# A change to a kernel

A Trainium2 kernel in raw Bass. Each change is traced through the code before it is run; then its result is given, and at the end why.

## The inputs

From the reference program:

~~~python
D_MODEL = 1024
BATCH = 1
SEQ = 512
DEPTH = 1
DEC_BATCH = 8
DEC_SEQ = 8
PAST_LEN = 2048
PAGE_SIZE = 128
SSM_WIDTH = D_MODEL // 2
SSM_GROUP = 16
SSM_GROUPS = SSM_WIDTH // SSM_GROUP
SSM_STATE = 64
DT_MIN = 0.001
DT_MAX = 0.1
SWA_HEADS = 8
SWA_KV_HEADS = 2
SWA_REP = SWA_HEADS // SWA_KV_HEADS
SWA_HEAD_DIM = 64
SWA_WIDTH = SWA_HEADS * SWA_HEAD_DIM
SWA_KV_WIDTH = SWA_KV_HEADS * SWA_HEAD_DIM
WINDOW = 128
REL_BUCKETS = 32
REL_MAX_DIST = 128
MEM_TOKENS = 256
MEM_HEADS = 4
MEM_HEAD_DIM = 128
MEM_WIDTH = MEM_HEADS * MEM_HEAD_DIM
N_BRANCHES = 3
IN_SPLITS = (SSM_WIDTH, SWA_WIDTH, SWA_KV_WIDTH, SWA_KV_WIDTH, MEM_WIDTH)
IN_COLS = sum(IN_SPLITS) + N_BRANCHES * D_MODEL
N_EXPERT_GROUPS = 4
EXPERTS_PER_GROUP = 8
N_EXPERTS = N_EXPERT_GROUPS * EXPERTS_PER_GROUP
TOP_K_IN_GROUP = 2
D_EXPERT = D_MODEL // 4
EPS = 1e-6
NEG_INF = -1e30
kernel_name = 'hybrid_s5_swa_sink_memx_hmoe_step'
~~~

The reference program's inputs, by name, type and shape:

~~~text
x_prompt: float32 [1, 512, 1024]
x_sample: float32 [8, 8, 1024]
cache_swa_k: float32 [1, 8, 128, 2, 64]
cache_swa_v: float32 [1, 8, 128, 2, 64]
state_ssm_re: float32 [1, 8, 32, 64]
state_ssm_im: float32 [1, 8, 32, 64]
cache_mem_k: float32 [1, 8, 256, 4, 128]
cache_mem_v: float32 [1, 8, 256, 4, 128]
mem_prompt: float32 [1, 256, 1024]
norm1_g: float32 [1, 1024]
w_in: float32 [1, 1024, 4864]
lam_re: float32 [1, 32, 64]
lam_im: float32 [1, 32, 64]
log_dt: float32 [1, 32]
bm_re: float32 [1, 32, 64, 16]
bm_im: float32 [1, 32, 64, 16]
cm_re: float32 [1, 32, 16, 64]
cm_im: float32 [1, 32, 16, 64]
d_skip: float32 [1, 512]
w_glu: float32 [1, 512, 512]
b_glu: float32 [1, 512]
sinks: float32 [1, 8]
rel_table: float32 [32, 8]
mem_norm_g: float32 [1, 1024]
w_mem_kv: float32 [1, 1024, 1024]
w_br_ssm: float32 [1, 512, 1024]
w_br_swa: float32 [1, 512, 1024]
w_br_mem: float32 [1, 512, 1024]
w_out: float32 [1, 1024, 1024]
norm2_g: float32 [1, 1024]
w_rg: float32 [1, 1024, 4]
b_rg: float32 [1, 4]
w_rexp: float32 [1, 1024, 32]
b_rexp: float32 [1, 32]
w_e_gate: float32 [1, 32, 1024, 256]
w_e_up: float32 [1, 32, 1024, 256]
w_e_down: float32 [1, 32, 256, 1024]
final_norm_g: float32 [1024]
~~~

## The kernel

This version passes the check below. Parts that the changes do not touch are left out, as marked.

~~~python
from contextlib import ExitStack
import concourse.bass as bass
from concourse import mybir
F32 = mybir.dt.float32
U32 = mybir.dt.uint32
I32 = mybir.dt.int32
ALU = mybir.AluOpType
ACT = mybir.ActivationFunctionType
AX = mybir.AxisListType.X
P = 128
D = 1024
KT = D // P
NP_, NB, NQ = 512, 8, 8
T = NP_ + NB * NQ
TT = 5
ROWS = [128, 128, 128, 128, 64]
TH = T // 2
G, CH, ST = 32, 16, 64
L = 8
NC = T // L
# ... lines 21 to 24 left out
NE, DE = 32, 256
PAIRS = 2 * T
RB = 64
OVER = 20
BLK = NE + OVER
NPAIR, NPAIR_ALL = NE // 2, BLK // 2
NOROW = 4096
# ... lines 32 to 34 left out
EPS = 1e-6
TWO_PI_A, TWO_PI_B, TWO_PI_C = 6.28125, 0.0019354820251464844, -1.7484555314695172e-07
MAGIC = 12582912.0
O_W = 0
O_X = 8192
O_TH = 12800
O_Z = 17408
O_O = 19712
O_H = O_Z
O_Q = 24320
# ... lines 45 to 49 left out
O_ONE = 31488
O_SM = 31616
O_PW = 32640
# ... lines 53 to 61 left out
A_VT, A_Y, A_UC, A_TAIL = O_A, O_A + 4096, O_A + 8704, O_A + 12800
A_US = A_TAIL
A_KS = A_TAIL + 2560
A_S = A_TAIL
# ... lines 66 to 77 left out
M_G2, M_GF, M_WR, M_BR = O_TH, O_TH + 1024, O_TH + 2048, O_TH + 2336
M_R = O_TH + 2372
M_XG, M_XGT = 22528, 24576
M_THE, M_HID, M_HT, M_YO = 26624, 27136, 27648, 28160
M_IDX = 30208
M_JUNK = O_PW
# ... lines 84 to 87 left out
def plan_chunks():
    chunks = []
    for first, end in ((0, NPAIR), (NPAIR, NPAIR_ALL)):
        for i in range(first, end + 1):
            chunks += [("gu", i, h, x) for h in range(2) for x in range(2)] if i < end else []
            chunks += [("d", i - 1, 0, x) for x in range(2)] if i > first else []
    return chunks
# ... lines 95 to 112 stand in the diff
    jobs += [f"q{m}" for m in range(4)] + [f"K{i}" for i in range(8)]
    jobs += [f"VT{i}" for i in range(4)] + [f"U{i}" for i in range(4)] + [f"B{i}" for i in range(4)]
    jobs += [f"g0{d}" for d in range(8)] + [f"qm{m}" for m in range(4)] + [f"Y{i}" for i in range(4)]
    jobs += [f"g{j}" for j in range(EARLY)]
# ... lines 117 to 119 left out
    jobs += ["S0"]
    for i in range(n + 1):
        jobs += [f"S{i + 1}"] if i + 1 < n else []
        jobs += [f"O{i - 1}"] if i >= 1 else []
# ... lines 124 to 131 stand in the diff
PIECES += [f"p{j}" for j in range(EARLY)]
for _j in range(EARLY, 16):
    PIECES += [f"p{_j}"] + ([f"g{_j + 3}a", f"g{_j + 3}b"] if _j + 3 < 16 else [])
# ... lines 135 to 145 left out
def build(nc, small, ssm, h0, xT, x, memT, wstream, wexp, bias, sbias, skT, sv, mkT, mv, cache_k, cache_v,
          const, rows, wr, out_y, out_kvp, out_mem, out_sk, out_sv, out_ssm):
    u_d = nc.dram_tensor("u_rows", [T, 512], F32)
    k_d = nc.dram_tensor("k_pad", [G, CH, 240], F32)
# ... lines 150 to 156 stand in the diff
            for i, (start, end) in enumerate(REGIONS):
                tensors.append(stack.enter_context(nc.sbuf_tensor(f"{name}{i}", [P, end - start], dtype)))
        return tensors
    sb = regions("sb", F32)
    with ExitStack() as ctx:
        def sem(name):
            return ctx.enter_context(nc.semaphore(name))
        ps = [ctx.enter_context(nc.psum_tensor(f"ps{i}", [P, 1024], F32)) for i in range(4)]
        def view(tensors, off, dims, p0=0, pn=P):
# ... lines 166 to 170 left out
        def at(off, *dims, p0=0, pn=P):
            return view(sb, off, dims, p0, pn)
        def pat(i, off, *dims, p0=0, pn=P):
            return bass.AP(ps[i], p0 * 1024 + off, [[1024, pn]] + [[s, n] for s, n in dims])
        ident = at(O_ID, (1, 128))
        ps_ready = sem("ps_ready")
        ps_free = [sem(f"ps_free{i}") for i in range(4)]
        vec_step, act_step, pool_step = sem("vec_step"), sem("act_step"), sem("pool_step")
# ... lines 179 to 185 stand in the diff
        exp_ssm, trig, ang_ready, par_ready = sem("exp_ssm"), sem("trig"), sem("ang_ready"), sem("par_ready")
        zero_set, y_built, vt_built = sem("zero_set"), sem("y_built"), sem("vt_built")
        ks_sb, vt_sb, ug_sb, b_sb = sem("ks_sb"), sem("vt_sb"), sem("ug_sb"), sem("b_sb")
        scan, scanned = sem("scan"), sem("scanned")
        yc_sb, gelu_in, gelu_th, zc_ready, z_sb = sem("yc_sb"), sem("gelu_in"), sem("gelu_th"), sem("zc_ready"), sem("z_sb")
        qm_sb, memn, memsq, mkv_sb, kmT_sb, thg_sb, zz_ready = (sem(n) for n in (
            "qm_sb", "memn", "memsq", "mkv_sb", "kmT_sb", "thg_sb", "zz_ready"))
        qz_ready, qzs_ready = sem("qz_ready"), sem("qzs_ready")
        stat_ready, exp_ready, p_ready, pt_ready, o_sb = (sem(n) for n in (
# ... lines 195 to 205 stand in the diff
        y_ld = [sem(f"y_ld{i}") for i in range(TT)]
        ew_ready = [sem(f"ew_ready{i}") for i in range(NSLOT)]
        ew_used = sem("ew_used")
        xg_ready = [sem(f"xg_ready{i}") for i in range(2)]
        y_sent = [sem(f"y_sent{i}") for i in range(2)]
        xt_ps, xT_sb, gu_ps, th_ready, hid_ready, hT_ps, hT_sb, y_ps, y_copied = (
            sem(n) for n in ("xt_ps", "xT_sb", "gu_ps", "th_ready", "hid_ready", "hT_ps", "hT_sb", "y_ps", "y_copied"))
        ssf, y_sum, y_done = sem("ssf"), sem("y_sum"), sem("y_done")
        out_st = sem("out_st")
        block = ctx.enter_context(nc.Block())
        def pair(job):
            return J[job] % 4
        def filled(eng, job):
            eng.wait_ge(ps_ready, J[job] + 1)
        def free_count(job):
            return J[job] // 4 + 1
        def wait_pos(eng, sem_, count):
            if count > 0:
                eng.wait_ge(sem_, count)
# ... lines 225 to 231 stand in the diff
                self.eng, self.step, self.count, self.last = eng, step, {}, None
            def do(self, ins, to=None, value=None):
                to = self.step if to is None else to
                ins.then_inc(to, 1)
                self.count[id(to)] = self.count.get(id(to), 0) + 1
                self.last = (to, self.count[id(to)] if value is None else value)
            def free(self, ins, job):
                self.do(ins, ps_free[pair(job)], free_count(job))
            def settle(self):
                self.eng.wait_ge(*self.last)
        @block.sync
        def _(sp):
            sp.wait_ge(ld["xT1"], 16)
            for s in range(RING):
                sp.dma_start(at(O_W + s * WB, (1, WB)), wstream[s]).then_inc(w_ready[s], 16)
            with sp.Fori(1, NBLOCKS // RING) as r:
                for s in range(RING):
                    sp.wait_ge(w_used, r * RING + (s + 1 - RING))
# ... lines 250 to 278 left out
        def _(pe):
            blocks_taken = [0]
            def take(job):
                if J[job] >= 4:
                    pe.wait_ge(ps_free[pair(job)], J[job] // 4)
            def weights():
                b = blocks_taken[0]
                blocks_taken[0] += 1
                pe.wait_ge(w_ready[b % RING], 16 * (b // RING + 1))
                return O_W + (b % RING) * WB
            owed = []
# ... lines 290 to 293 left out
            def mm(*a, **kw):
                return signed(nc.tensor.matmul(*a, **kw))
# ... lines 296 to 305 left out
            def rows_of(job, off, w, wn, n, src, t, kts=KT, wstep=None, srcw=T):
                wstep = wn if wstep is None else wstep
                R = ROWS[t]
                for kt in range(kts):
                    if job == "u0" and off == 0:
                        pe.wait_ge(xn_ready, kt + 1)
                    last = mm(pat(pair(job), off, (1, n), pn=R), at(src + kt * srcw + t * 128, (1, R)),
                              at(w + kt * wstep, (1, n)), start=(kt == 0), stop=(kt == kts - 1))
                return last
# ... lines 315 to 394 left out
            for i in range(4):
                take(f"Y{i}")
                for n in range(8):
                    g = 8 * i + n
                    dst = pat(pair(f"Y{i}"), n * 128, (1, 128), pn=NC)
# ... lines 400 to 498 left out
            def outputs(n):
# ... lines 500 to 515 left out
                elif kind == "ws":
                    pe.wait_ge(ld["svn"], 16)
                    pe.wait_ge(svn_ready, 16)
                    for kv in range(2):
                        for bb in range(NB):
                            dst = pat(p, kv * 256 + bb * 32, (1, 32), pn=64)
                            col = (kv * 2 + bb // 4) * 128 + (bb % 4) * 32
# ... lines 523 to 546 left out
            def piece(name):
# ... lines 548 to 557 left out
                else:
                    src = {"c": O_Z, "p": O_O + n // 8 * 2304}[kind]
# ... lines 560 to 583 left out
                    piece(q)
                if n < n_units:
                    turn(n)
# ... lines 587 to 598 stand in the diff
                take(f"x2T{t}")
                for kt in range(KT):
# ... lines 601 to 629 stand in the diff
                return SLOTS_E[n % NSLOT]
            def turn_rows(i):
                pe.wait_ge(xg_ready[i % 2], 16 * (i // 2 + 1))
# ... lines 633 to 681 left out
            def pairs(i0, i1):
                turn_rows(i0)
                for i in range(i0, i1):
                    body(i, first=(i == i0), last=(i == i1 - 1))
                turn_hidden(i1 - 1)
# ... lines 687 to 692 stand in the diff
            c = Chain(act, act_step)
            fn = nc.scalar.activation
            for i in range(2):
                act.dma_start(at(O_X + i * 4 * T, (1, 4 * T)), xT[:, i * 4 * T:(i + 1) * 4 * T]).then_inc(ld[f"xT{i}"], 16)
            act.dma_start(at(O_SM, (1, N_SMALL)), small).then_inc(ld["small"], 16)
            act.dma_start(at(O_TH, (1, 2048)), ssm).then_inc(ld["ssm"], 16)
            act.dma_start(at(O_ID, (1, 128)), const[:, 0:128]).then_inc(ld["const"], 16)
            act.wait_ge(ld["small"], 16)
            fn(at(O_SM + S_T, (1, 32)), at(O_SM + S_LD, (1, 32)), ACT.Exp).then_inc(exp_ssm, 1)
            for i in range(2):
                act.wait_ge(ld[f"xT{i}"], 16)
                fn(at(A_Y + i * 4 * T, (1, 4 * T)), at(O_X + i * 4 * T, (1, 4 * T)), ACT.Square).then_inc(x_sq, 1)
            act.wait_ge(ang_ready, 1)
            fn(at(O_SM + S_T + 32, (1, 32)), at(O_SM + S_T + 64, (1, 32)), ACT.Exp).then_inc(exp_ssm, 1)
            fn(at(O_SM + S_T + 96, (1, 64)), at(O_SM + S_T + 160, (1, 64)), ACT.Sin).then_inc(trig, 1)
            roots = [0]
            def root(ap):
                roots[0] += 1
                act.wait_ge(ms_ready, roots[0])
                fn(ap, ap, ACT.Sqrt).then_inc(root_ready, 1)
# ... lines 713 to 718 left out
            for t in range(TT):
                R = ROWS[t]
                copy_out(f"u{t}", at(A_US + t * 512, (1, 512), pn=R), pat(pair(f"u{t}"), 0, (1, 512), pn=R), u_sb)
            for t in range(TT):
                R = ROWS[t]
# ... lines 724 to 742 left out
            def early_gate(j):
                job = f"g{j}"
                filled(act, job)
                c.free(fn(at(O_UG + j * T, (TH, 2), (1, TH)), pat(pair(job), 0, (512, 2), (1, TH)), ACT.Tanh, scale=0.5), job)
            for i in range(4):
# ... lines 748 to 750 left out
                fn(at(A_GL + (i % 2) * 1024, (1, 1024), pn=NC), at(A_GL + (i % 2) * 1024, (1, 1024), pn=NC), ACT.Tanh,
                   scale=0.7978845608028654).then_inc(gelu_th, 1)
# ... lines 753 to 774 left out
            for m in range(4):
                filled(act, f"G{m}")
                c.free(fn(at(A_THG + m * T, (TH, 2), (1, TH)), pat(pair(f"G{m}"), 0, (512, 2), (1, TH)), ACT.Tanh, scale=0.5,
                          bias=at(O_SM + S_BG + m, (1, 1))), f"G{m}")
# ... lines 779 to 782 left out
            def exponentials(n):
# ... lines 784 to 788 left out
                if kind in ("w", "ws"):
                    keys = 136 if kind == "ws" else (256 if a else 128)
                    for m in range(4):
                        fn(at(sc + m * 256, (1, keys)), at(sc + m * 256, (1, keys)), ACT.Exp,
                           bias=at(stat(n, 1) + m, (1, 1)), accum_out=at(stat(n, 3) + m, (1, 1)))
                    fn(at(stat(n, 4), (1, 4)), at(stat(n, 2), (1, 4)), ACT.Exp).then_inc(exp_ready, 1)
                else:
                    for m in range(4 if kind == "m" else 1):
                        ins = fn(at(sc + m * 256, (1, 256)), pat(pair(f"S{n}"), m * 256, (1, 256)), ACT.Exp, scale=MEM_SCALE,
                                 bias=at(stat(n, 1) + m, (1, 1)), accum_out=at(stat(n, 3) + m, (1, 1)))
# ... lines 799 to 835 left out
            def gate_half(name):
# ... lines 837 to 841 left out
                if half:
                    act.wait_ge(*c.last)
                    act.sem_inc(gate_sb, 1)
# ... lines 845 to 856 left out
            def copy_x2T(t):
                R = ROWS[t]
                if t >= 2:
# ... lines 860 to 873 stand in the diff
            fn(at(R_ED, (1, 5)), at(R_ED, (1, 5)), ACT.Exp).then_inc(gate_e, 1)
            def rows_turned(i):
                act.wait_ge(xt_ps, i + 1)
                wait_pos(act, gu_ps, i - 1)
                fn(at(M_XGT + (i % 2) * 1024, (1, 1024)), pat(0, 0, (1, 1024)), ACT.Copy).then_inc(xT_sb, 1)
            def hidden_turned(i):
                act.wait_ge(hT_ps, i + 1)
                wait_pos(act, y_ps, i - 1)
                fn(at(M_HT + (i % 2) * 256, (1, 256)), pat(2, 0, (1, 256)), ACT.Copy).then_inc(hT_sb, 1)
# ... lines 883 to 899 left out
            def square(t):
                R = ROWS[t]
# ... lines 902 to 904 left out
                fn(at(M_JUNK, (1, D), pn=R), at(O_H + t * D, (1, D), pn=R), ACT.Square,
                   accum_out=at(R_SS + 8 + t, (1, 1), pn=R)).then_inc(ssf, 1)
# ... lines 907 to 912 left out
        def _(dve):
# ... lines 914 to 917 left out
            def op(ins, settle=True):
                c.do(ins)
                if settle:
                    c.settle()
            roots = [0]
            def inverse(ap):
                c.settle()
                dve.sem_inc(ms_ready, 1)
                roots[0] += 1
                dve.wait_ge(root_ready, roots[0])
                op(v.reciprocal(ap, ap))
# ... lines 929 to 947 left out
            for kt in range(KT):
                ins = v.scalar_tensor_tensor(at(O_X + kt * T, (1, T)), at(O_X + kt * T, (1, T)),
# ... lines 950 to 1008 left out
            for hf in range(2):
                dims = ((144, 16), (CH, 9), (1, CH))
                g0 = 16 * hf
                dst = at(A_Y + g0 * 144, *dims)
# ... lines 1013 to 1084 left out
            def advance(src, dst, k):
# ... lines 1086 to 1091 left out
                for comp, term in ((0, 3), (1, 2)):
                    part = at(A_S + comp * CS + dst, (1, G))
# ... lines 1094 to 1099 left out
            for n in range(NB):
                src, dst = (64 + n) * G, (73 + n) * G
# ... lines 1102 to 1129 left out
            for kt in range(KT):
                ins = v.scalar_tensor_tensor(at(A_MK + kt * MEM, (1, MEM)), at(A_MK + kt * MEM, (1, MEM)),
# ... lines 1132 to 1134 left out
            ins = v.scalar_tensor_tensor(at(O_Z, (1, 4 * T)), at(A_THG, (1, 4 * T)), 1.0, at(O_Z, (1, 4 * T)), ALU.add, ALU.mult)
# ... lines 1136 to 1139 left out
            def maxima(n):
# ... lines 1141 to 1145 left out
                if kind in ("w", "ws"):
# ... lines 1147 to 1154 left out
                    else:
# ... lines 1156 to 1158 left out
                        for kv in range(2):
                            ins = v.scalar_tensor_tensor(at(sc + kv * 512, (256, 2), (1, keys)),
# ... lines 1161 to 1220 left out
            for n in range(n_units + 2):
# ... lines 1222 to 1230 left out
                if n + 1 < n_units and UNITS[n + 1] == ("ms", 0, 0):
                    filled(dve, f"S{n + 1}")
                    place(1)
                for q in pieces_at(n):
                    if q[0] != "g":
# ... lines 1236 to 1324 stand in the diff
                op(v.tensor_scalar(at(dst, (1, n)), at(dst, (1, n)), MAGIC, None, ALU.subtract))
            whole(nb, cnt, 32, 1)
# ... lines 1327 to 1367 stand in the diff
                th, hid = at(M_THE + (i % 2) * 256, (1, 256)), at(M_HID + (i % 2) * 256, (1, 256))
                v.scalar_tensor_tensor(th, th, 1.0, g, ALU.add, ALU.mult).then_inc(t_ready, 1)
                dve.wait_ge(t_ready, i + 1)
# ... lines 1371 to 1376 left out
            def pairs(i0, i1):
                for i in range(i0, i1):
                    hidden(i)
                    if i > i0:
# ... lines 1381 to 1388 stand in the diff
                dve.wait_ge(y_ld[t], 32)
                op(v.scalar_tensor_tensor(h, at(A_WG + t * 2048, (1, D), pn=R), at(R_W0 + t, (1, 1), pn=R), h, ALU.mult, ALU.add))
                c.do(v.scalar_tensor_tensor(h, at(A_WG + t * 2048 + D, (1, D), pn=R), at(R_W1 + t, (1, 1), pn=R), h,
                                            ALU.mult, ALU.add), y_sum)
            def finish(t):
                R = ROWS[t]
                h = at(O_H + t * D, (1, D), pn=R)
                ss = at(R_SS + 8 + t, (1, 1), pn=R)
# ... lines 1397 to 1406 left out
        def _(pool):
# ... lines 1408 to 1414 left out
            for t in range(TT):
                R = ROWS[t]
# ... lines 1417 to 1471 left out
            for t in range(TT):
                R = ROWS[t]
                filled(pool, ("c7", "c7", "p7", "p7", "p15")[t])
                pool.dma_start(at(O_H + t * D, (1, D), pn=R), x[t * 128:t * 128 + R, :]).then_inc(ld["x"], 16)
            pool.wait_ge(gate_used, 16)
# ... lines 1477 to 1506 stand in the diff
            def gather(i):
                wait_pos(pool, xt_ps, i - 1)
                pool.indirect_dma_start(
                    out=at(M_XG + (i % 2) * 1024, (1, D)), out_offset=None, in_=x2_d[:, :],
                    in_offset=bass.IndirectOffsetOnAxis(at(M_IDX + 128 + i, (1, 1)).bitcast(U32), 0),
# ... lines 1512 to 1518 left out
            def pairs(i0, i1):
# ... lines 1520 to 1525 left out
                        scatter(i - 1)
                scatter(i1 - 1)
                for s in range(2):
# ... lines 1529 to 1534 stand in the diff
                for k in range(2):
                    pool.dma_start(at(A_WG + t * 2048 + k * D, (1, D), pn=R),
                                   y_d[k * T + t * 128:k * T + t * 128 + R, :]).then_inc(y_ld[t], 16)
            for t in range(TT):
                R = ROWS[t]
# ... lines 1540 to 1545 left out
def kernel(**inputs):
# ... lines 1547 to 1551 left out
    cat, tile = np.concatenate, np.tile
# ... lines 1553 to 1570 left out
    at = np.cumsum([0, 512, 512, 256, 512])
    ar = np.arange
# ... lines 1573 to 1596 left out
    table = cat([a["rel_table"], np.full((1, 8), -1e30, f32)])
# ... lines 1598 to 1600 left out
    bias = biases(ar(P), ar(256)).transpose(0, 2, 1).reshape(P, -1)
    sb_ = biases(ar(NQ), ar(136)).transpose(0, 2, 1).reshape(NQ, 2, 4, 136)
    sbias = tile(sb_.transpose(2, 0, 1, 3).reshape(32, -1), (4, 1))
    ck, cv = (a[m][0].reshape(NB, P, P) for m in ("cache_swa_k", "cache_swa_v"))
    skT = ck.transpose(2, 0, 1)
# ... lines 1606 to 1613 stand in the diff
    ins = dict(small=small, ssm=ssm, h0=h0, xT=xT, x=x, memT=memT, wstream=wstream, wexp=wexp, bias=bias, sbias=sbias,
               skT=skT, sv=sv, mkT=mkT, mv=mv, cache_k=ck, cache_v=cv, const=const.astype(f32), rows=rows, wr=wr)
    outs = dict(out_y=(T, D), out_kvp=(P, 256), out_mem=(MEM, 1024), out_sk=(NB, P, P), out_sv=(NB, P, P),
                out_ssm=(P, 9 * G))
# ... lines 1618 to 1634 left out
~~~

## The check

Each version is built for the chip and then run in the instruction-level simulator with its race detector on. The run must end, and the outputs must be finite and agree with the reference within bounds. A version can fail by a data race, a semaphore race, a deadlock, NaN or inf, wrong values, a read of memory that it has not written, or a refusal by the build. The simulator fills memory that was never written with NaN and refuses most reads of bytes that still belong to an earlier tile. The race detector takes semaphore waits and drains, with what follows from them, as order. Queue order serves between TensorE's matmuls and transposes, except in the row-tile case below; on another engine it does not order a compute instruction's write after an earlier compute instruction's read, whatever the distance. It also counts as data races, when nothing orders them, two engines on one PSUM bank and 32-partition quadrant, reads included; two matmuls from different row tiles of one tiling mode into one bank and quadrant; and two Pool instructions in which different Q7 cores both read or both write the same 16 partitions, the cores being counted from each operand's start partition. A wait on an engine's compute instruction covers its earlier compute instructions. Most reads of SBUF or PSUM bytes last written under another tensor's name are refused, padding included.

## Change 1, to the kernel above

~~~diff
--- before.py
+++ after.py
@@ -95,18 +95,21 @@
 CHUNKS = plan_chunks()
 CHUNK_AT = {name: n for n, name in enumerate(CHUNKS)}
 N_MAIN = 6 * NPAIR
-C_TRI, C_IOTA, C_PF, C_NOROW, N_CONST = 128, 256, 288, 298, 298 + NPAIR_ALL
+C_TRI, C_IOTA, C_PF, N_CONST = 128, 256, 320, 330
 _at = [M_R]
 def _take(n):
     _at[0] += n
     return _at[0] - n
-R_TRI, R_IOTA, R_PF, R_NOROW = _take(128), _take(32), _take(10), _take(NPAIR_ALL)
+R_TRI, R_IOTA, R_PF = _take(128), _take(64), _take(10)
 R_LG, R_GP, R_GM, R_IX = _take(36 * TT), _take(8 * TT), _take(8 * TT), _take(8 * TT)
 R_GX, R_GE, R_OG, R_EP, R_EM, R_ED = _take(TT), _take(4 * TT), _take(4 * TT), _take(8 * TT), _take(8 * TT), _take(TT)
-R_EK, R_MK, R_M, R_TM = _take(2 * TT), _take(64 * TT), _take(32 * TT), _take(32 * OVER)
-R_RK, R_NB, R_RA, R_OB, R_FL, R_OV = _take(192), _take(96), _take(10), _take(10), _take(10), _take(10)
-R_SL, R_PI, R_W0, R_W1, R_SS, R_HB = _take(10), _take(10), _take(TT), _take(TT), _take(16), _take(10)
-R_MC = R_RK
+R_EK, R_MK, R_M, R_MC = _take(2 * TT), _take(64 * TT), _take(32 * TT), _take(32 * TT)
+R_TM = O_PW + 1024
+R_NB, R_RA, R_OB, R_FL, R_OV = _take(96), _take(10), _take(10), _take(10), _take(10)
+R_W0, R_W1, R_SS, R_EPS = _take(TT), _take(TT), _take(16), _take(1)
+R_RH, R_EV, R_TB = _take(256), _take(128), _take(64)
+R_BV, R_CNT = R_LG, R_TM
+assert 10 * OVER <= 36 * TT + 8 * TT
 assert _at[0] <= O_Z
 def plan_jobs():
     jobs = ["ssq"] + [f"u{t}" for t in range(TT)] + [f"kv{t}" for t in range(TT)] + ["kT"]
@@ -124,8 +127,11 @@
         jobs += pieces_at(i)
         jobs += [f"T{i}"] if i < n else []
     jobs += pieces_at(n + 1)
-    jobs += [f"w{b}{t}" for b in range(4) for t in range(TT)]
-    jobs += ["x2T0"] + [j for t in range(TT) for j in ([f"x2T{t + 1}"] if t + 1 < TT else []) + [f"lg{t}"]] + ["rk"]
+    for t in range(TT):
+        jobs += [f"w0{t}"] + ([f"rk{t - 2}"] if t >= 2 else []) + [f"w1{t}"]
+        jobs += ([f"x2T{t - 1}"] if t >= 1 else []) + ([f"tb{t - 2}"] if t >= 2 else [])
+        jobs += [f"w2{t}"] + ([f"lg{t - 1}"] if t >= 1 else []) + [f"w3{t}"]
+    jobs += [f"rk{TT - 2}", f"x2T{TT - 1}", f"tb{TT - 2}", f"lg{TT - 1}", f"rk{TT - 1}", f"tb{TT - 1}", "cnt"]
     return {j: i for i, j in enumerate(jobs)}
 EARLY = 4
 PIECES = [f"c{d}" for d in range(8)] + [f"g{j}{h}" for j in range(EARLY, EARLY + 3) for h in "ab"]
@@ -150,7 +156,6 @@
     kvs_d = nc.dram_tensor("kv_sample", [64, 256], F32)
     x2_d = nc.dram_tensor("xn2_rows", [T, D], F32)
     y_d = nc.dram_tensor("expert_rows", [PAIRS, D], F32)
-    tab_d = nc.dram_tensor("pair_table", [P * NPAIR_ALL, 1], U32)
     def regions(name, dtype):
         tensors = []
         with ExitStack() as stack:
@@ -179,7 +184,7 @@
         w_ready = [sem(f"w_ready{i}") for i in range(RING)]
         w_used = sem("w_used")
         ld = {n: sem("ld_" + n) for n in ("small", "ssm", "xT0", "xT1", "const", "h0", "memT", "bias", "samp", "svn", "uc", "T",
-                                          "x", "rows", "wr", "tab", "tb")}
+                                          "x", "rows", "wr")}
         x_sq, ones_set, xn_ready = sem("x_sq"), sem("ones_set"), sem("xn_ready")
         u_sb, kv_sb, kT_sb, q_sb = sem("u_sb"), sem("kv_sb"), sem("kT_sb"), sem("q_sb")
         u_out, kvs_out, kz_out = sem("u_out"), sem("kvs_out"), sem("kz_out")
@@ -195,11 +200,10 @@
             "stat_ready", "exp_ready", "p_ready", "pt_ready", "o_sb"))
         ldmk, ldmv = [sem("ldmk0"), sem("ldmk1")], [sem("ldmv0"), sem("ldmv1")]
         gate_sb, gate_used, h_ready = sem("gate_sb"), sem("gate_used"), sem("h_ready")
-        ss2, x2_ready, x2T_sb, lg_sb, gate_d, gate_e, m_onehot, rk_sb, slot_ready, tab_set, idx_ready = (
-            sem(n) for n in ("ss2", "x2_ready", "x2T_sb", "lg_sb", "gate_d", "gate_e", "m_onehot", "rk_sb",
-                             "slot_ready", "tab_set", "idx_ready"))
+        ss2, rt_ready, x2_ready, x2T_sb, gate_d, gate_e, m_onehot, oh_ready, idx_ready = (
+            sem(n) for n in ("ss2", "rt_ready", "x2_ready", "x2T_sb", "gate_d", "gate_e", "m_onehot", "oh_ready", "idx_ready"))
+        oh2_ready, tb2_ps, eps_set, over_step = sem("oh2_ready"), sem("tb2_ps"), sem("eps_set"), sem("over_step")
         xg_clear = sem("xg_clear")
-        scat = sem("scat")
         mk_used, mv_used, t_ready, svn_ready, up_sb, ms_ready, root_ready = sem("mk_used"), sem("mv_used"), sem("t_ready"), sem("svn_ready"), sem("up_sb"), sem("ms_ready"), sem("root_ready")
         k_out = [sem(f"k_out{i}") for i in range(4)]
         x2_out = [sem(f"x2_out{i}") for i in range(2)]
@@ -225,7 +229,7 @@
         def gate_slot(j):
             return O_UG + j * T if j < EARLY else O_PW + (j % 3) * T
         def overflow(eng):
-            eng.wait_ge(idx_ready, 1)
+            eng.wait_ge(idx_ready, 2)
             return eng.value_load(at(M_IDX + 256 + OVER, (1, 1), pn=1).bitcast(I32), min_val=0, max_val=OVER)
         class Chain:
             def __init__(self, eng, step):
@@ -587,12 +591,6 @@
             for q in pieces_at(n_units + 1):
                 piece(q)
             pe.wait_ge(gate_used, 16)
-            for b in range(4):
-                w = weights()
-                for t in range(TT):
-                    take(f"w{b}{t}")
-                    rows_of(f"w{b}{t}", 0, w, 256, 256, O_Q, t).then_inc(ps_ready, 1)
-                owed.append((w_used, 1))
             def turn_norm(t):
                 R = ROWS[t]
                 pe.wait_ge(x2_ready, t + 1)
@@ -601,29 +599,61 @@
                     last = turn_tile(pat(pair(f"x2T{t}"), kt * 128, (1, R)),
                                      at(M_X2 + (t % 2) * 1024 + kt * 128, (1, 128), pn=R), at(O_ID, (1, R), pn=R))
                 last.then_inc(ps_ready, 1)
-            pe.wait_ge(ld["wr"], 16)
-            turn_norm(0)
-            for t in range(TT):
-                R = ROWS[t]
-                if t + 1 < TT:
-                    turn_norm(t + 1)
+            def logits(t):
+                R = ROWS[t]
                 pe.wait_ge(x2T_sb, t + 1)
                 take(f"lg{t}")
                 for kt in range(KT):
                     last = mm(pat(pair(f"lg{t}"), 0, (1, 36), pn=R), at(M_X2T + (t % 2) * 1024 + kt * 128, (1, R)),
                               at(M_WR + kt * 36, (1, 36)), start=(kt == 0), stop=(kt == KT - 1))
                 last.then_inc(ps_ready, 1)
-            pe.wait_ge(m_onehot, 1)
-            take("rk")
-            p = pair("rk")
-            for t in range(TT + 1):
-                R = ROWS[t] if t < TT else 128
-                dst = pat(p, t * 32, (1, 32), pn=R)
+            def ranks(t):
+                R = ROWS[t]
+                pe.wait_ge(m_onehot, t + 1)
+                take(f"rk{t}")
+                dst = pat(pair(f"rk{t}"), 0, (1, 32), pn=R)
+                last = mm(dst, at(R_TRI, (1, R), pn=R), at(R_M + t * 32, (1, 32), pn=R), start=True, stop=(t == 0))
                 if t:
-                    last = mm(dst, at(O_ONE, (1, R)), at(R_MC + (t - 1) * 32, (1, 32)), start=True, stop=(t == TT))
-                if t < TT:
-                    last = mm(dst, at(R_TRI, (1, R), pn=R), at(R_M + t * 32, (1, 32), pn=R), start=(t == 0), stop=True)
-            last.then_inc(ps_ready, 1)
+                    last = mm(dst, at(O_ONE, (1, R)), at(R_MC + (t - 1) * 32, (1, 32)), start=False, stop=True)
+                last.then_inc(ps_ready, 1)
+            def table(t):
+                R = ROWS[t]
+                pe.wait_ge(oh_ready, t + 1)
+                take(f"tb{t}")
+                for x in range(2):
+                    for k in range(2):
+                        last = mm(pat(pair(f"tb{t}"), 0, (1, NPAIR), p0=RB * x, pn=RB),
+                                  at(R_RH + (t % 2) * 128 + k * RB, (1, RB), pn=R),
+                                  at(R_EV + (t % 2) * 64 + k * 32 + x, (2, NPAIR), pn=R), start=(k == 0), stop=(k == 1))
+                last.then_inc(ps_ready, 1)
+            pe.wait_ge(ld["wr"], 16)
+            w_out = [None] * 4
+            for t in range(TT):
+                for b in range(4):
+                    if t == 0:
+                        w_out[b] = weights()
+                    take(f"w{b}{t}")
+                    rows_of(f"w{b}{t}", 0, w_out[b], 256, 256, O_Q, t).then_inc(ps_ready, 1)
+                    if t == TT - 1:
+                        owed.append((w_used, 1))
+                    if b == 0 and t >= 2:
+                        ranks(t - 2)
+                    if b == 1 and t >= 1:
+                        turn_norm(t - 1)
+                    if b == 1 and t >= 2:
+                        table(t - 2)
+                    if b == 2 and t >= 1:
+                        logits(t - 1)
+            ranks(TT - 2)
+            turn_norm(TT - 1)
+            table(TT - 2)
+            logits(TT - 1)
+            ranks(TT - 1)
+            table(TT - 1)
+            pe.wait_ge(m_onehot, TT + 1)
+            take("cnt")
+            mm(pat(pair("cnt"), 0, (1, 32)), at(O_ONE, (1, 128)), at(R_MC + (TT - 1) * 32, (1, 32)),
+               start=True, stop=True).then_inc(ps_ready, 1)
             def weights_of(name):
                 n = CHUNK_AT[name]
                 pe.wait_ge(ew_ready[n % NSLOT], 16 * (n // NSLOT + 1))
@@ -687,6 +717,13 @@
                 down(i1 - 1)
             pairs(0, NPAIR)
             with pe.If(overflow(pe) > 0):
+                pe.wait_ge(oh2_ready, 1)
+                for x in range(2):
+                    for n in range(10):
+                        R = ROWS[n % TT]
+                        last = mm(pat(2, 512, (1, OVER // 2), p0=RB * x, pn=RB), at(R_TM + n * RB, (1, RB), pn=R),
+                                  at(R_BV + n * OVER + x, (2, OVER // 2), pn=R), start=(n == 0), stop=(n == 9))
+                last.then_inc(tb2_ps, 1)
                 pairs(NPAIR, NPAIR_ALL)
         @block.scalar
         def _(act):
@@ -860,14 +897,16 @@
                     filled(act, f"lg{t - 2}")
                 copy_out(f"x2T{t}", at(M_X2T + (t % 2) * 1024, (128, KT), (1, R)),
                          pat(pair(f"x2T{t}"), 0, (128, KT), (1, R)), x2T_sb)
+            act.wait_ge(eps_set, 1)
             for t in range(TT):
                 R = ROWS[t]
-                act.wait_ge(h_ready, 15 + t + 1)
-                fn(at(M_JUNK, (1, D), pn=R), at(O_H + t * D, (1, D), pn=R), ACT.Square,
-                   accum_out=at(R_SS + t, (1, 1), pn=R)).then_inc(ss2, 1)
-                root(at(R_SS + t, (1, 1), pn=R))
                 if t >= 1:
                     copy_x2T(t - 1)
+                act.wait_ge(h_ready, 4 * (t + 1))
+                ss = at(R_SS + t, (1, 1), pn=R)
+                fn(at(M_JUNK, (1, D), pn=R), at(O_H + t * D, (1, D), pn=R), ACT.Square, accum_out=ss).then_inc(ss2, 1)
+                act.wait_ge(ss2, t + 1)
+                fn(ss, ss, ACT.Sqrt, scale=1.0 / D, bias=at(R_EPS, (1, 1), pn=R)).then_inc(rt_ready, 1)
             copy_x2T(TT - 1)
             act.wait_ge(gate_d, 1)
             fn(at(R_GE, (1, 20)), at(R_GE, (1, 20)), ACT.Exp).then_inc(gate_e, 1)
@@ -1236,89 +1275,111 @@
                         piece(q)
             c.settle()
             dve.wait_ge(ld["x"], 16 * TT)
-            for b in range(4):
-                for t in range(TT):
-                    R, job = ROWS[t], f"w{b}{t}"
-                    filled(dve, job)
-                    h = at(O_H + t * D + b * 256, (1, 256), pn=R)
-                    c.free(v.scalar_tensor_tensor(h, pat(pair(job), 0, (1, 256), pn=R), 0.5, h, ALU.mult, ALU.add), job)
-                    c.settle()
-                    dve.sem_inc(h_ready, 1)
             dve.wait_ge(ld["rows"], 32)
             op(v.memset(at(R_LG, (1, 36 * TT)), 0.0), False)
             op(v.memset(at(R_GP, (1, 8 * TT)), -3.0e38), False)
-            def logits(t):
-                R = ROWS[t]
-                filled(dve, f"lg{t}")
-                c.free(v.tensor_tensor(at(R_LG + 36 * t, (1, 36), pn=R), pat(pair(f"lg{t}"), 0, (1, 36), pn=R),
-                                       at(M_BR, (1, 36), pn=R), ALU.add), f"lg{t}")
+            c.do(v.memset(at(R_EPS, (1, 1)), EPS), eps_set)
             dve.wait_ge(ld["wr"], 16)
-            for t in range(TT):
+            n5 = TT
+            def add_h(b, t):
+                R, job = ROWS[t], f"w{b}{t}"
+                filled(dve, job)
+                h = at(O_H + t * D + b * 256, (1, 256), pn=R)
+                c.free(v.scalar_tensor_tensor(h, pat(pair(job), 0, (1, 256), pn=R), 0.5, h, ALU.mult, ALU.add), job)
+                c.settle()
+                dve.sem_inc(h_ready, 1)
+            def norm(t):
                 R = ROWS[t]
                 ss = at(R_SS + t, (1, 1), pn=R)
-                dve.wait_ge(ss2, t + 1)
-                op(v.tensor_scalar(ss, ss, 1.0 / D, EPS, ALU.mult, ALU.add))
-                inverse(ss)
+                dve.wait_ge(rt_ready, t + 1)
+                op(v.reciprocal(ss, ss))
                 if t >= 2:
                     dve.wait_ge(x2_out[t % 2], 16 * (t // 2))
                     filled(dve, f"x2T{t - 2}")
                 c.do(v.scalar_tensor_tensor(at(M_X2 + (t % 2) * 1024, (1, D), pn=R), at(O_H + t * D, (1, D), pn=R), ss,
                                             at(M_G2, (1, D), pn=R), ALU.mult, ALU.mult), x2_ready)
+            def choose(t):
+                R, lg, gp, gm, ix = ROWS[t], R_LG + 36 * t, R_GP + 8 * t, R_GM + 8 * t, R_IX + 8 * t
+                ep, em, gx, mk = R_EP + 8 * t, R_EM + 8 * t, R_GX + t, R_MK + 32 * t
+                filled(dve, f"lg{t}")
+                c.free(v.tensor_tensor(at(lg, (1, 36), pn=R), pat(pair(f"lg{t}"), 0, (1, 36), pn=R), at(M_BR, (1, 36), pn=R),
+                                       ALU.add), f"lg{t}")
+                c.settle()
+                op(v.tensor_copy(at(gp, (1, 4)), at(lg, (1, 4))))
+                op(v.max(at(gm, (1, 8)), at(gp, (1, 8))))
+                op(v.max_index(at(ix, (1, 8)).bitcast(U32), at(gm, (1, 8)), at(gp, (1, 8))))
+                op(v.tensor_copy(at(gx, (1, 1)), at(ix, (1, 1)).bitcast(U32)))
+                op(v.tensor_tensor(at(R_OG + 4 * t, (1, 4)), at(R_IOTA, (1, 4)), at(gx, (0, 4)), ALU.is_equal))
+                op(v.tensor_tensor(at(R_TM, (8, 4), (1, 8)), at(lg + 4, (8, 4), (1, 8)), at(R_OG + 4 * t, (1, 4), (0, 8)), ALU.mult))
+                op(v.tensor_reduce(at(ep, (1, 8)), at(R_TM, (1, 8), (8, 4)), AX, ALU.add))
+                op(v.max(at(em, (1, 8)), at(ep, (1, 8))))
+                op(v.max_index(at(ix, (1, 8)).bitcast(U32), at(em, (1, 8)), at(ep, (1, 8))))
+                ek = at(R_EK + t, (n5, 2))
+                op(v.tensor_copy(ek, at(ix, (1, 2)).bitcast(U32)))
+                op(v.scalar_tensor_tensor(ek, at(gx, (0, 2)), 8.0, ek, ALU.mult, ALU.add))
+                op(v.tensor_tensor(at(mk, (32 * n5, 2), (1, 32)), at(R_IOTA, (0, 2), (1, 32)), at(R_EK + t, (n5, 2), (0, 32)),
+                                   ALU.is_equal))
+                if R < P:
+                    op(v.memset(at(R_M + 32 * t, (1, 32)), 0.0))
+                c.do(v.tensor_tensor(at(R_M + 32 * t, (1, 32), pn=R), at(mk, (1, 32), pn=R), at(mk + 32 * n5, (1, 32), pn=R),
+                                     ALU.add), m_onehot)
+                c.settle()
+                c.do(v.tensor_tensor(at(R_EV + (t % 2) * 64, (32, 2), (1, 32)), at(mk, (32 * n5, 2), (1, 32)),
+                                     at(R_PF + t, (n5, 2), (0, 32)), ALU.mult))
+                mc = at(R_MC + 32 * t, (1, 32))
+                if t:
+                    ins = v.tensor_tensor(mc, at(R_MC + 32 * (t - 1), (1, 32)), at(R_M + 32 * t, (1, 32)), ALU.add)
+                else:
+                    ins = v.tensor_copy(mc, at(R_M, (1, 32)))
+                c.do(ins, m_onehot if t == TT - 1 else None)
+            def place_rows(t):
+                R, mk = ROWS[t], R_MK + 32 * t
+                filled(dve, f"rk{t}")
+                c.free(v.tensor_tensor(at(R_TM, (32, 2), (1, 32), pn=R), at(mk, (32 * n5, 2), (1, 32), pn=R),
+                                       pat(pair(f"rk{t}"), 0, (0, 2), (1, 32), pn=R), ALU.mult), f"rk{t}")
+                c.settle()
+                op(v.tensor_reduce(at(R_RA + t, (n5, 2), pn=R), at(R_TM, (32, 2), (1, 32), pn=R), AX, ALU.add))
+                c.do(v.tensor_tensor(at(R_RH + (t % 2) * 128, (RB, 2), (1, RB), pn=R), at(R_IOTA, (0, 2), (1, RB), pn=R),
+                                     at(R_RA + t, (n5, 2), (0, RB), pn=R), ALU.is_equal), oh_ready)
+            def add_table(t):
+                filled(dve, f"tb{t}")
+                tb, part = at(R_TB, (1, NPAIR)), pat(pair(f"tb{t}"), 0, (1, NPAIR))
+                c.free(v.tensor_tensor(tb, tb, part, ALU.add) if t else v.tensor_copy(tb, part), f"tb{t}")
+                c.settle()
+            def numbers(src, col, n):
+                f, z = at(src, (1, n)), at(R_TB + 32, (1, n))
+                op(v.tensor_scalar(z, f, 0.0, float(NOROW + 1), ALU.is_equal, ALU.mult))
+                op(v.scalar_tensor_tensor(f, z, -1.0, f, ALU.add, ALU.add))
+                op(v.tensor_scalar(z, f, float(T), -float(T), ALU.is_ge, ALU.mult), False)
+                op(v.tensor_copy(at(M_IDX + col, (1, n)).bitcast(U32), f))
+                op(v.tensor_tensor(z, z, f, ALU.add))
+                c.do(v.tensor_copy(at(M_IDX + 128 + col, (1, n)).bitcast(U32), z), idx_ready)
+            for t in range(TT):
+                add_h(0, t)
                 if t >= 2:
-                    logits(t - 2)
-            logits(TT - 2)
-            logits(TT - 1)
-            c.settle()
-            n5 = TT
-            op(v.tensor_copy(at(R_GP, (8, n5), (1, 4)), at(R_LG, (36, n5), (1, 4))))
-            for t in range(n5):
-                op(v.max(at(R_GM + 8 * t, (1, 8)), at(R_GP + 8 * t, (1, 8))), False)
-            c.settle()
-            for t in range(n5):
-                op(v.max_index(at(R_IX + 8 * t, (1, 8)).bitcast(U32), at(R_GM + 8 * t, (1, 8)), at(R_GP + 8 * t, (1, 8))), False)
-            c.settle()
-            op(v.tensor_copy(at(R_GX, (1, n5)), at(R_IX, (8, n5)).bitcast(U32)), False)
-            op(v.tensor_tensor(at(R_GE, (4, n5), (1, 4)), at(R_LG, (36, n5), (1, 4)), at(R_GM, (8, n5), (0, 4)), ALU.subtract))
-            op(v.tensor_tensor(at(R_OG, (4, n5), (1, 4)), at(R_IOTA, (0, n5), (1, 4)), at(R_GX, (1, n5), (0, 4)), ALU.is_equal))
-            op(v.tensor_tensor(at(R_TM, (32, n5), (8, 4), (1, 8)), at(R_LG + 4, (36, n5), (8, 4), (1, 8)),
-                               at(R_OG, (4, n5), (1, 4), (0, 8)), ALU.mult))
-            op(v.tensor_reduce(at(R_EP, (8, n5), (1, 8)), at(R_TM, (32, n5), (1, 8), (8, 4)), AX, ALU.add))
-            for t in range(n5):
-                op(v.max(at(R_EM + 8 * t, (1, 8)), at(R_EP + 8 * t, (1, 8))), False)
-            c.settle()
-            for t in range(n5):
-                op(v.max_index(at(R_IX + 8 * t, (1, 8)).bitcast(U32), at(R_EM + 8 * t, (1, 8)), at(R_EP + 8 * t, (1, 8))), False)
+                    place_rows(t - 2)
+                add_h(1, t)
+                if t >= 2:
+                    add_table(t - 2)
+                add_h(2, t)
+                if t >= 1:
+                    choose(t - 1)
+                add_h(3, t)
+                if t == TT - 1:
+                    place_rows(t - 1)
+                norm(t)
+            add_table(TT - 2)
+            choose(TT - 1)
+            place_rows(TT - 1)
+            add_table(TT - 1)
+            numbers(R_TB, 0, NPAIR)
+            op(v.tensor_tensor(at(R_GE, (4, n5), (1, 4)), at(R_LG, (36, n5), (1, 4)), at(R_GM, (8, n5), (0, 4)), ALU.subtract), False)
             c.do(v.tensor_tensor(at(R_ED, (1, n5)), at(R_EM + 1, (8, n5)), at(R_EM, (8, n5)), ALU.subtract), gate_d)
             c.settle()
-            op(v.tensor_copy(at(R_EK, (n5, 2), (1, n5)), at(R_IX, (1, 2), (8, n5)).bitcast(U32)))
-            op(v.scalar_tensor_tensor(at(R_EK, (n5, 2), (1, n5)), at(R_GX, (0, 2), (1, n5)), 8.0, at(R_EK, (n5, 2), (1, n5)),
-                                      ALU.mult, ALU.add))
-            op(v.tensor_tensor(at(R_MK, (32, 2 * n5), (1, 32)), at(R_IOTA, (0, 2 * n5), (1, 32)),
-                               at(R_EK, (1, 2 * n5), (0, 32)), ALU.is_equal))
-            op(v.tensor_tensor(at(R_M, (1, 32 * n5)), at(R_MK, (1, 32 * n5)), at(R_MK + 32 * n5, (1, 32 * n5)), ALU.add))
-            op(v.memset(at(R_M + 32 * 4, (1, 32), p0=64, pn=64), 0.0))
-            op(v.tensor_copy(at(R_MC, (1, 32)), at(R_M, (1, 32))))
-            for t in range(1, n5):
-                ins = v.tensor_tensor(at(R_MC + 32 * t, (1, 32)), at(R_MC + 32 * (t - 1), (1, 32)), at(R_M + 32 * t, (1, 32)), ALU.add)
-                c.do(ins, m_onehot if t == n5 - 1 else None)
-                c.settle()
-            dve.wait_ge(gate_e, 2)
-            op(v.tensor_reduce(at(R_W0, (1, n5)), at(R_GE, (4, n5), (1, 4)), AX, ALU.add), False)
-            op(v.tensor_scalar(at(R_W1, (1, n5)), at(R_ED, (1, n5)), 1.0, None, ALU.add))
-            op(v.tensor_tensor(at(R_W0, (1, n5)), at(R_W0, (1, n5)), at(R_W1, (1, n5)), ALU.mult))
-            op(v.reciprocal(at(R_W0, (1, n5)), at(R_W0, (1, n5))))
-            op(v.tensor_scalar(at(R_W0, (1, n5)), at(R_W0, (1, n5)), 0.5, None, ALU.mult))
-            op(v.tensor_tensor(at(R_W1, (1, n5)), at(R_W0, (1, n5)), at(R_ED, (1, n5)), ALU.mult), False)
-            filled(dve, "rk")
-            for t in range(TT + 1):
-                R = ROWS[t] if t < TT else 128
-                ins = v.tensor_copy(at(R_RK + 32 * t, (1, 32), pn=R), pat(pair("rk"), 32 * t, (1, 32), pn=R))
-                if t < TT:
-                    c.do(ins)
-                else:
-                    c.free(ins, "rk")
-            op(v.memset(at(R_RK + 32 * 4, (1, 32), p0=64, pn=64), 0.0))
-            cnt, nb, inc, ovo = R_RK + 160, R_NB, R_NB + 32, R_NB + 64
+            cnt, nb, inc, ovo = R_CNT, R_NB, R_NB + 32, R_NB + 64
+            filled(dve, "cnt")
+            c.free(v.tensor_copy(at(cnt, (1, 32)), pat(pair("cnt"), 0, (1, 32))), "cnt")
+            c.settle()
             def whole(dst, src, n, less):
                 op(v.tensor_scalar(at(dst, (1, n)), at(src, (1, n)), 1.0 / RB, -(less + RB / 2 - 0.5) / RB, ALU.mult, ALU.add))
                 op(v.tensor_scalar(at(dst, (1, n)), at(dst, (1, n)), MAGIC, None, ALU.add))
@@ -1327,41 +1388,18 @@
             op(v.tensor_scalar(at(nb, (1, 32)), at(nb, (1, 32)), 0.0, None, ALU.max))
             op(v.tensor_tensor_scan(at(inc, (1, 32)), at(O_ONE, (1, 32)), at(nb, (1, 32)), 0.0, ALU.mult, ALU.add))
             op(v.tensor_tensor(at(ovo, (1, 32)), at(inc, (1, 32)), at(nb, (1, 32)), ALU.subtract))
-            op(v.tensor_tensor(at(R_TM, (160, 2), (1, 160)), at(R_MK, (160, 2), (1, 160)), at(R_RK, (0, 2), (1, 160)), ALU.mult))
-            op(v.tensor_reduce(at(R_RA, (1, 10)), at(R_TM, (32, 10), (1, 32)), AX, ALU.add))
-            op(v.tensor_tensor(at(R_TM, (32, 10), (1, 32)), at(R_MK, (32, 10), (1, 32)), at(ovo, (0, 10), (1, 32)), ALU.mult))
-            op(v.tensor_reduce(at(R_OB, (1, 10)), at(R_TM, (32, 10), (1, 32)), AX, ALU.add), False)
-            ra, ob, fl, ov, ek = (at(o, (1, 10)) for o in (R_RA, R_OB, R_FL, R_OV, R_EK))
-            whole(R_FL, R_RA, 10, 0)
-            op(v.tensor_scalar(ov, fl, 1.0, None, ALU.is_ge), False)
-            op(v.tensor_tensor(ob, ob, fl, ALU.add))
-            op(v.tensor_scalar(ob, ob, float(NE - 1), None, ALU.add))
-            op(v.tensor_tensor(ob, ob, ek, ALU.subtract))
-            op(v.tensor_tensor(ob, ob, ov, ALU.mult))
-            op(v.tensor_tensor(ob, ob, ek, ALU.add))
-            op(v.scalar_tensor_tensor(ra, fl, -float(RB), ra, ALU.mult, ALU.add))
-            hb = at(R_HB, (1, 10))
-            op(v.tensor_scalar(hb, ob, 0.5, -0.25, ALU.mult, ALU.add))
-            op(v.tensor_scalar(hb, hb, MAGIC, None, ALU.add))
-            op(v.tensor_scalar(hb, hb, MAGIC, None, ALU.subtract))
-            op(v.scalar_tensor_tensor(ra, ob, float(RB), ra, ALU.mult, ALU.add))
-            op(v.scalar_tensor_tensor(ra, hb, -float(P), ra, ALU.mult, ALU.add))
-            op(v.scalar_tensor_tensor(ra, ra, float(NPAIR_ALL), hb, ALU.mult, ALU.add))
-            op(v.tensor_copy(at(R_SL, (1, 10)).bitcast(U32), ra), False)
-            c.do(v.tensor_copy(at(R_PI, (1, 10)).bitcast(U32), at(R_PF, (1, 10))), slot_ready)
             op(v.tensor_tensor(at(R_TM, (32, OVER), (1, 32)), at(inc, (0, OVER), (1, 32)), at(R_IOTA, (1, OVER), (0, 32)), ALU.is_le))
             op(v.tensor_reduce(at(R_TM, (1, OVER)), at(R_TM, (32, OVER), (1, 32)), AX, ALU.add))
             op(v.tensor_scalar(at(R_TM, (1, OVER)), at(R_TM, (1, OVER)), float(NE - 1), None, ALU.min))
             op(v.tensor_copy(at(M_IDX + 256, (1, OVER)).bitcast(I32), at(R_TM, (1, OVER))), False)
             c.do(v.tensor_copy(at(M_IDX + 256 + OVER, (1, 1)).bitcast(I32), at(inc + 31, (1, 1))), idx_ready)
-            dve.wait_ge(ld["tb"], 16)
-            tb, tf, tg = M_IDX, M_IDX + 64, M_IDX + 128
-            def ids(o):
-                return at(o, (1, NPAIR_ALL))
-            op(v.tensor_copy(ids(tf), ids(tb).bitcast(U32)))
-            op(v.tensor_scalar(ids(tg), ids(tf), float(T), -float(T), ALU.is_ge, ALU.mult))
-            op(v.tensor_tensor(ids(tf), ids(tf), ids(tg), ALU.add))
-            c.do(v.tensor_copy(ids(tg).bitcast(U32), ids(tf)), idx_ready)
+            dve.wait_ge(gate_e, 2)
+            op(v.tensor_reduce(at(R_W0, (1, n5)), at(R_GE, (4, n5), (1, 4)), AX, ALU.add), False)
+            op(v.tensor_scalar(at(R_W1, (1, n5)), at(R_ED, (1, n5)), 1.0, None, ALU.add))
+            op(v.tensor_tensor(at(R_W0, (1, n5)), at(R_W0, (1, n5)), at(R_W1, (1, n5)), ALU.mult))
+            op(v.reciprocal(at(R_W0, (1, n5)), at(R_W0, (1, n5))))
+            op(v.tensor_scalar(at(R_W0, (1, n5)), at(R_W0, (1, n5)), 0.5, None, ALU.mult))
+            op(v.tensor_tensor(at(R_W1, (1, n5)), at(R_W0, (1, n5)), at(R_ED, (1, n5)), ALU.mult))
             def hidden(i):
                 dve.wait_ge(th_ready, i + 1)
                 g, u = pat(1, (i % 2) * 512, (1, 256)), pat(1, (i % 2) * 512 + 256, (1, 256))
@@ -1381,8 +1419,26 @@
                         result(i - 1)
                 result(i1 - 1)
             pairs(0, NPAIR)
+            main, c = c, Chain(dve, over_step)
             with dve.If(overflow(dve) > 0):
+                ra, ob, fl, ov = (at(o, (1, 10)) for o in (R_RA, R_OB, R_FL, R_OV))
+                op(v.tensor_tensor(at(R_TM, (32, 10), (1, 32)), at(R_MK, (32, 10), (1, 32)), at(ovo, (0, 10), (1, 32)), ALU.mult))
+                op(v.tensor_reduce(ob, at(R_TM, (32, 10), (1, 32)), AX, ALU.add), False)
+                whole(R_FL, R_RA, 10, 0)
+                op(v.tensor_scalar(ov, fl, 1.0, None, ALU.is_ge), False)
+                op(v.scalar_tensor_tensor(ob, fl, -1.0, ob, ALU.add, ALU.add), False)
+                op(v.scalar_tensor_tensor(ra, fl, -float(RB), ra, ALU.mult, ALU.add))
+                op(v.tensor_tensor(ov, ov, at(R_PF, (1, 10)), ALU.mult), False)
+                bv = at(R_BV, (OVER, 10), (1, OVER))
+                op(v.tensor_tensor(bv, at(R_IOTA, (0, 10), (1, OVER)), at(R_OB, (1, 10), (0, OVER)), ALU.is_equal))
+                op(v.tensor_tensor(bv, bv, at(R_OV, (1, 10), (0, OVER)), ALU.mult))
+                c.do(v.tensor_tensor(at(R_TM, (RB, 10), (1, RB)), at(R_IOTA, (0, 10), (1, RB)), at(R_RA, (1, 10), (0, RB)),
+                                     ALU.is_equal), oh2_ready)
+                dve.wait_ge(tb2_ps, 1)
+                op(v.tensor_copy(at(R_TB, (1, OVER // 2)), pat(2, 512, (1, OVER // 2))))
+                numbers(R_TB, NPAIR, OVER // 2)
                 pairs(NPAIR, NPAIR_ALL)
+            c = main
             def combine(t):
                 R = ROWS[t]
                 h = at(O_H + t * D, (1, D), pn=R)
@@ -1477,30 +1533,14 @@
             pool.dma_start(at(M_G2, (1, 2048)), bass.AP(rows.tensor, rows.offset, [[0, P], [1, 2048]])).then_inc(ld["rows"], 16)
             pool.dma_start(at(M_WR, (1, 324)), wr).then_inc(ld["wr"], 16)
             pool.dma_start(at(R_TRI, (1, N_CONST - 128)), const[:, 128:N_CONST]).then_inc(ld["rows"], 16)
-            pool.wait_ge(ld["rows"], 32)
-            c = Chain(pool, pool_step)
-            c.do(nc.gpsimd.tensor_copy(at(M_IDX, (1, NPAIR_ALL)).bitcast(U32), at(R_NOROW, (1, NPAIR_ALL))))
-            c.settle()
-            pool.dma_start(tab_d[:, :].rearrange("(p b) o -> p (b o)", b=NPAIR_ALL), at(M_IDX, (1, NPAIR_ALL)).bitcast(U32))\
-                .then_inc(tab_set, 16)
-            filled(pool, f"w3{TT - 1}")
-            nc.gpsimd.memset(at(M_XG, (1, 2048)), 0.0).then_inc(xg_clear, 1)
             for t in range(TT):
                 R = ROWS[t]
+                if t == TT - 1:
+                    filled(pool, f"w3{t}")
+                    nc.gpsimd.memset(at(M_XG, (1, 2048)), 0.0).then_inc(xg_clear, 1)
                 pool.wait_ge(x2_ready, t + 1)
                 pool.dma_start(x2_d[t * 128:t * 128 + R, :], at(M_X2 + (t % 2) * 1024, (1, D), pn=R)).then_inc(x2_out[t % 2], 16)
-            pool.wait_ge(slot_ready, 1)
-            pool.wait_ge(tab_set, 16)
-            for k in range(2):
-                for t in range(TT):
-                    R = ROWS[t]
-                    pool.indirect_dma_start(
-                        out=tab_d[:, :], out_offset=bass.IndirectOffsetOnAxis(at(R_SL + k * TT + t, (1, 1), pn=R).bitcast(U32), 0),
-                        in_=at(R_PI + k * TT + t, (1, 1), pn=R).bitcast(U32), in_offset=None).then_inc(scat, 16)
-            pool.wait_ge(scat, 160)
-            pool.dma_start(at(M_IDX, (1, NPAIR_ALL)).bitcast(U32), tab_d[:, :].rearrange("(p b) o -> p (b o)", b=NPAIR_ALL))\
-                .then_inc(ld["tb"], 16)
-            pool.wait_ge(idx_ready, 2)
+            pool.wait_ge(idx_ready, 1)
             pool.wait_ge(x2_out[0], 48)
             pool.wait_ge(x2_out[1], 32)
             pool.wait_ge(xg_clear, 1)
@@ -1529,6 +1569,7 @@
                     pool.wait_ge(y_sent[s], 16 * (i1 // 2))
             pairs(0, NPAIR)
             with pool.If(overflow(pool) > 0):
+                pool.wait_ge(idx_ready, 3)
                 pairs(NPAIR, NPAIR_ALL)
             for t in range(TT):
                 R = ROWS[t]
@@ -1606,8 +1647,8 @@
     sv = cv.transpose(1, 0, 2).reshape(P, -1)
     mkT = a["cache_mem_k"][0].transpose(0, 3, 2, 1).reshape(NB, P, -1)
     mv = a["cache_mem_v"][0].reshape(NB, 2, P, 512).transpose(0, 2, 1, 3).reshape(NB, P, -1)
-    pid = cat([k * T + t * 128 + ar(P)[:, None] for k in range(2) for t in range(TT)], axis=1)
-    const = cat([np.eye(P), np.triu(np.ones((P, P)), 1), tile(ar(32), (P, 1)), pid, np.full((P, NPAIR_ALL), NOROW)], axis=1)
+    pid = 1 + cat([k * T + t * 128 + ar(P)[:, None] for k in range(2) for t in range(TT)], axis=1)
+    const = cat([np.eye(P), np.triu(np.ones((P, P)), 1), tile(ar(64), (P, 1)), pid], axis=1)
     rows = cat([a["norm2_g"][0], a["final_norm_g"]])[None]
     wr = cat([a["w_rg"][0], a["w_rexp"][0]], axis=1)
     wr = cat([columns_block(wr, ar(36)), tile(cat([a["b_rg"][0], a["b_rexp"][0]]), (P, 1))], axis=1)
~~~

### Trace

1. Hunks in order.
- Layout: `R_IOTA` widens to 64, `R_TM` moves to `O_PW + 1024`. New: `R_RH`, `R_EV`, `R_TB`, `R_EPS`, `R_BV` and `R_CNT` (the last two are aliases).
- Jobs: the 20 `w` jobs interleave with `rk{t}`, `x2T{t}`, `tb{t}`, `lg{t}`, and `cnt` comes last.
- `tab_d`, `ld["tab"]`, `ld["tb"]`, `tab_set`, `scat` and `slot_ready` go.
- `overflow` waits `idx_ready` 2.
- PE: `ranks`, `table`, `logits`, four held weight blocks, and an overflow table in pair 2, bank 1.
- ACT: Sqrt with bias `R_EPS`, `rt_ready`, and `h_ready` at 4(t+1).
- DVE: per-tile `choose`, `place_rows`, `add_table`, `numbers`, and an overflow branch on a new Chain.
- Pool: the DRAM table is gone, the memset is later, and it waits `idx_ready` 1, then 3 in overflow.
- Host constants: pid+1, iota 64.

2. Space. The takes are 202 + 300 + 130 + 650 + 136 + 27 + 448 = 1893 words. From `M_R` = 15172 they end at 17065, under `O_Z` 17408. The const DMA is 330-128 = 202 words, equal to TRI 128 + IOTA 64 + PF 10. `R_TM` needs 640 words and ends at `O_PW`+1664, inside the third gate slot's end of 1728. `M_JUNK` ends at +1024. The first `R_TM` write follows `filled lg0`, which follows PE's `gate_used` 16. `R_BV` needs 200 words of 220. This closes.

3. Job order. For t=0: w00, w10, w20, w30. For t=1: w01, w11, x2T0, w21, lg0, w31. For t=2: w02, rk0, w12, x2T1, tb0, w22, lg1, w32. The PE loop issues the same. The tail rk3, x2T4, tb3, lg4, rk4, tb4, cnt also matches. Each job has one `ps_ready` increment and one free.

4. Is there a cycle? PE at x2T3 (t=4) needs `x2_ready` 4, given by `norm(3)` at the end of iteration 3. That needs `rt_ready` 4, whose ACT step first copies x2T2, issued by PE after w13. At t=4 DVE runs `place_rows(3)` before `norm(4)`. PE issues rk3 before it waits `x2_ready` 5, and rk3 needs `m_onehot` 4 from `choose(3)`, done before w34 is consumed. `norm(4)` waits `x2_out[0]` 32, from t=0 and 2. No cycle.

5. Weights. `WB` is not printed; if a block is 8×256 = 2048 words, `O_W` at 0..8192 holds four. The four blocks are taken at t=0 and owed at t=4. Block 4's reload of older ring slots depends on `w_used` increments that earlier blocks owe to the first mm of w00. Nothing needs a fifth block.

6. Double buffers. `place_rows(4)` overwrites `R_RH` slot 0 last read by table(2); `add_table(2)` ran in iteration 4. `place_rows(3)` overwrites slot 1, with tb1 consumed at t=3. `choose(4)` overwrites `R_EV` slot 0 after `add_table(3)`. PE's `oh_ready` t+1 covers the earlier `R_EV` write, because a wait on an engine's compute instruction covers its earlier compute instructions. `m_onehot` is 5 after `R_M` of tile 4 and 6 after the last `R_MC`. The count matches TT+1.

7. Values. `ranks(t)` gives the strict prefix in the tile plus `R_MC(t-1)`. The table matmul sends rank r of expert 2i+x to partition 64x+r, column i, the same placement as the old slot formula. Zero means empty: z=4097, so f=4096, and z+f = 3520 after the subtraction, as before. The two `x` groups start in different quadrants, so `start=True` of one does not clear the other; the Trainium skill's PSUM page gives the zero region as bank × written quadrants. K=64 against K=128 in `ranks(4)` is not two row tiles of one tiling mode. This closes.

8. Eps and root. ACT waits `ss2` t+1 before Sqrt in place, and DVE waits `rt_ready`. `inverse` and `root` each lose five uses, so their counts stay paired. This closes.

9. Overflow branch. `op` closes over the rebound `c`. `over_step` counts from 0. `idx_ready` in that Chain records 1 while the real value is 3, but no printed settle follows directly. `R_RA` rows 64..127 of columns 4 and 9 are not written by `place_rows(4)` and are read at full height. PE takes only `pn=R`, so the values do not reach the table. Whether those bytes were written earlier in the `O_TH` area rests on lines left out.

10. Moved placement. `M_X2` and `M_X2T` are now written while `O_Q` is still read by later w jobs. Their addresses are in lines left out, so nothing is concluded.

11. PSUM handover to the experts. The old last job, `rk`, was copied out before `slot_ready` and so before any gather. Now `numbers(R_TB, 0, NPAIR)` raises `idx_ready` to 1. Only later does DVE run `filled(dve, "cnt")` and `c.free(v.tensor_copy(at(cnt, (1, 32)), pat(pair("cnt"), ...)))`. Pool needs `pool.wait_ge(idx_ready, 1)` and may gather row block 0. PE, after issuing the cnt matmul, passes `xg_ready[0]` and transposes into pair 0, 1024 columns. No printed wait names `ps_free[pair("cnt")]`.

12. Which pairs are exposed? In the printed lines, pair 0 has its first write behind `xg_ready` only. Pair 1 (gate/up) is behind `xT_sb`, from ACT after `gate_d` 1 and its Exps. `gate_d` comes from the `R_ED` op, issued before the cnt copy, so it covers nothing later. Pair 2 (hT) needs DVE's `hid_ready`, after the copy in DVE order with settles, so it is ordered. The later y output follows it. By the printed lines, the race is therefore possible when `pair("cnt")` is 0 or 1.

13. The value of `J["cnt"]`. Forty jobs stand between w00 and cnt, so cnt's pair equals w00's index mod 4. That index depends on lines 117 to 119 and the unit list, which are left out. The printed lines leave it open. The cnt copy reads columns 0..31 of bank 0 in its pair, and both exposed writers touch bank 0 there. The PSUM page of the Trainium skill counts a TensorE write with a VectorE read on one bank and quadrant as a collision.

14. Weighing. Order, counts, values and space close. The one access with no printed ordering is DVE's read of `cnt` against the first expert transposes or gate matmuls, raised by signalling `idx_ready` before the copy. By the printed lines it is open for two of four residues. `R_RA` ranks below it. The forecast is a PSUM data race at the cnt handover, with a pass nearly as likely if cnt falls in pair 2 or 3.

Verdict before the run: it fails with a data race (chance of passing: 49 in 100).

### Result

The version passed the check. It also gave the right result on a Trainium2 chip.

## Why change 1 passed

A near version deadlocked:

~~~text
DeadlockException: Deadlock detected!
simulate(): machine quiescent with 11 timeline(s) still parked — deadlock:
  Core 0: DVE waits for an instruction of its own.
  The program has branches, so an instruction said to be still to come may never run.
  Core 0: DVE is stuck at I-6920 (TensorScalarPtr, kernel.py:1445): vec_step (Sem105) is 323 and must be >= 340. DVE I-6922 (TensorScalarPtr, kernel.py:1444) would add 1, but comes 1 instruction after this wait, on the same engine; 13 more instructions would add to it.
[cut]
~~~

From that version to this one:

~~~diff
--- before.py
+++ after.py
@@ -203,5 +203,5 @@
         ss2, rt_ready, x2_ready, x2T_sb, gate_d, gate_e, m_onehot, oh_ready, idx_ready = (
             sem(n) for n in ("ss2", "rt_ready", "x2_ready", "x2T_sb", "gate_d", "gate_e", "m_onehot", "oh_ready", "idx_ready"))
-        oh2_ready, tb2_ps, eps_set = sem("oh2_ready"), sem("tb2_ps"), sem("eps_set")
+        oh2_ready, tb2_ps, eps_set, over_step = sem("oh2_ready"), sem("tb2_ps"), sem("eps_set"), sem("over_step")
         xg_clear = sem("xg_clear")
         mk_used, mv_used, t_ready, svn_ready, up_sb, ms_ready, root_ready = sem("mk_used"), sem("mv_used"), sem("t_ready"), sem("svn_ready"), sem("up_sb"), sem("ms_ready"), sem("root_ready")
@@ -1420,4 +1420,5 @@
                 result(i1 - 1)
             pairs(0, NPAIR)
+            main, c = c, Chain(dve, over_step)
             with dve.If(overflow(dve) > 0):
                 ra, ob, fl, ov = (at(o, (1, 10)) for o in (R_RA, R_OB, R_FL, R_OV))
@@ -1438,4 +1439,5 @@
                 numbers(R_TB, NPAIR, OVER // 2)
                 pairs(NPAIR, NPAIR_ALL)
+            c = main
             def combine(t):
                 R = ROWS[t]
~~~

The place that could most easily have broken is the skippable overflow branch. `Chain.do` counts increments in Python while the kernel is built, and `settle` turns that count into an absolute wait. Instructions inside `with dve.If(overflow(dve) > 0):` are counted whether or not they run.

In the near version the branch used the main chain, on `vec_step`. Its printed code holds 17 increments of that semaphore:
- 2 for the first multiply and reduce
- 3 in `whole(R_FL, R_RA, 10, 0)`
- 6 from `is_ge` to the second `bv` operation
- 1 for the copy from PSUM
- 5 in `numbers`

The message says 323 against 340, a gap of exactly 17. So the branch was skipped, and a later DVE settle waited for increments that never came. The stuck instruction is likely in `combine`, which follows the branch.

Here `main, c = c, Chain(dve, over_step)` gives the branch its own semaphore and count, and `c = main` restores the old one. `op` looks up `c` when called, so it follows both rebindings. `over_step`, `oh2_ready` and `tb2_ps` are waited on only inside the branch in the printed lines, as is `idx_ready` 3. The rule comes from the code and the message. For these inputs the near version's run skipped the branch; its interior is likely not run here either.

The trace in hindsight. Step 9 went wrong by omission. It noted "`op` closes over the rebound `c`. `over_step` counts from 0" but never asked what the main chain's next wait would be when the branch is skipped. `combine` calls `op` after `c = main`; comparing the build-time count with the increments that ran would have identified and closed the main risk.

Steps 11 to 14 then forecast a race on `cnt`. Freeing `cnt` after `numbers(R_TB, 0, NPAIR)` is real, but step 13 admitted that the pair was open and step 12 found two of four pairs ordered. A possibility was ranked as the forecast. The passing run reported no such race in this version; whether the pair or an unprinted wait orders it is not shown. Step 13 also miscounts: 39 jobs stand between `w00` and `cnt`. The index distance is 40, so its residue is right.

Step 9's other doubt, `R_RA` rows 64 to 127 in columns 4 and 9, sits only in the overflow branch; likely not run.

To carry over. When a helper counts semaphore increments at build time and a change puts its instructions inside a runtime `If`, check that the first wait after the branch is met with the branch skipped, and that any separate count is restored there.
